# A change to a kernel

A Trainium2 kernel in Tile for eight cores. Each change is traced through the code before it is run; then its result is given, and at the end why.

## The inputs

From the reference program:

~~~python
D_MODEL = 1024
BATCH = 1
SEQ = 1024
DEPTH = 1
DEC_BATCH = 1
DEC_SEQ = 1024
PAST_LEN = 128
HEAD_DIM = 64
HEADS_PER_GROUP = 4
ATTN_PATTERNS = ((128, 1), (512, 4), (2048, 16))
N_ATTN_HEADS = HEADS_PER_GROUP * len(ATTN_PATTERNS)
ATTN_WIDTH = N_ATTN_HEADS * HEAD_DIM
ATTN_OUT_WIDTH = HEADS_PER_GROUP * HEAD_DIM
ROPE_DIM = HEAD_DIM // 4
ROPE_THETA = 500000.0
POOL_WINDOWS = (2, 4, 8, 16)
POOL_WIDTH = D_MODEL // 2
POOL_GROUP = POOL_WIDTH // len(POOL_WINDOWS)
IN_WIDTH = POOL_WIDTH + 3 * ATTN_WIDTH
D_FF = -(-8 * D_MODEL // (3 * 256)) * 256
BLOCK_Q = 64
NORM_EPS = 1e-6
kernel_name = "gated_pool_dilated_attn_encoder"
_drawn_inputs = setup_float32
def setup_float32(seed: int = 0) -> dict:
    key = jax.random.key(0)
    ks = jax.random.split(key, 18)
    f32 = jnp.float32
    def dense(k, shape, fan_in):
        return jax.random.normal(k, shape, f32) * (fan_in ** -0.5)
    def gain(k, shape):
        return 1.0 + 0.05 * jax.random.normal(k, shape, f32)
    return {
        "x_prompt": jax.random.normal(ks[0], (BATCH, SEQ, D_MODEL), f32),
        "x_sample": jax.random.normal(ks[1], (DEC_BATCH, DEC_SEQ, D_MODEL), f32),
        "norm_mix": gain(ks[2], (DEPTH, D_MODEL)),
        "w_in": dense(ks[3], (DEPTH, D_MODEL, IN_WIDTH), D_MODEL),
        "pool_maps": dense(ks[4], (DEPTH, len(POOL_WINDOWS), POOL_GROUP, POOL_GROUP), POOL_GROUP),
        "pool_scale": gain(ks[5], (DEPTH, POOL_WIDTH)),
        "w_up_pool": dense(ks[6], (DEPTH, POOL_WIDTH, D_MODEL), POOL_WIDTH),
        "w_up_attn": dense(ks[7], (DEPTH, ATTN_OUT_WIDTH, D_MODEL), ATTN_OUT_WIDTH),
        "w_gate": dense(ks[8], (DEPTH, D_MODEL, 2 * D_MODEL), D_MODEL),
        "b_gate": 0.02 * jax.random.normal(ks[9], (DEPTH, 2 * D_MODEL), f32),
        "w_out": dense(ks[10], (DEPTH, D_MODEL, D_MODEL), D_MODEL),
        "norm_ffn": gain(ks[11], (DEPTH, D_MODEL)),
        "w_ffn_gate": dense(ks[12], (DEPTH, D_MODEL, D_FF), D_MODEL),
        "w_ffn_up": dense(ks[13], (DEPTH, D_MODEL, D_FF), D_MODEL),
        "w_ffn_down": dense(ks[14], (DEPTH, D_FF, D_MODEL), D_FF),
        "norm_final": gain(ks[15], (D_MODEL,)),
    }
def setup_float32(seed=0):
    import zlib
    import numpy as np
    out = dict(_drawn_inputs(seed))
    spreads = {}
    factors = {'b_gate': 8.0}
    for name, (base, spread) in spreads.items():
        noise = np.random.default_rng([zlib.crc32(name.encode()), seed]).standard_normal(out[name].shape)
        drawn = base * np.exp(spread * noise) if base else spread * noise
        out[name] = __import__('jax').numpy.asarray(drawn.astype(out[name].dtype))
    for name, factor in factors.items():
        out[name] = (out[name] * factor).astype(out[name].dtype)
    return out
def setup_inputs():
    return {k: jnp.asarray(v).astype(jnp.bfloat16) for k, v in setup_float32(0).items()}
~~~

## The kernel

This version passes the check below.

~~~python
import numpy as np
import ml_dtypes
import concourse.bass as bass
from concourse import mybir
from concourse.kernels.custom_comms.mesh import tile_mesh_alltoall_device
from concourse.libnrt import PhysicalAddress, get_dma_mask_from_physical, logical_to_physical_core_id
BF = mybir.dt.bfloat16
F32 = mybir.dt.float32
ACT = mybir.ActivationFunctionType
ALU = mybir.AluOpType
GROUPS = [list(range(8))]
EPS = 1e-6
NEG = -1e30
def input_shard_spec():
    return {}
def _tables():
    half = 8
    inv = (500000.0 ** (-np.arange(half, dtype=np.float32) / half)).astype(np.float32)
    ang = np.arange(1024, dtype=np.float32)[:, None] * inv[None, :]
    cos, sin = np.cos(ang).T, np.sin(ang).T
    c = np.ones((128, 1024), np.float32)
    s = np.zeros((128, 1024), np.float32)
    rot = np.zeros((128, 128), np.float32)
    for b in (0, 64):
        c[b : b + 8] = cos
        c[b + 8 : b + 16] = cos
        s[b : b + 8] = sin
        s[b + 8 : b + 16] = sin
        for e in range(8):
            rot[b + e + 8, b + e] = -1.0
            rot[b + e, b + e + 8] = 1.0
    q = np.arange(128)[:, None]
    k = np.arange(256)[None, :]
    mid = np.where((k >= q) & (k <= q + 128), 0.0, NEG)
    first = np.where(np.abs(k - q) <= 64, 0.0, NEG)
    last = np.where(np.abs(k - 128 - q) <= 64, 0.0, NEG)
    k2 = np.arange(128)[None, :]
    m2 = np.where((q % 2) == (k2 % 2), 0.0, NEG)
    ident = np.eye(128)
    pos = np.arange(1024)
    icnt = np.zeros((4, 1024), np.float32)
    for i, w in enumerate((2, 4, 8, 16)):
        lo = np.clip(pos - w // 2, 0, 1024)
        hi = np.clip(pos + w // 2, 0, 1024)
        icnt[i] = 1.0 / (hi - lo).astype(np.float32)
    bf = ml_dtypes.bfloat16
    return (
        ident.astype(bf),
        np.concatenate([rot, mid, first, last, m2], axis=1).astype(bf),
        np.concatenate([c, s], axis=1).astype(bf),
        icnt,
    )
def kernel(tc, ins, outs):
    nc = tc.nc
    pid = nc.partition_id()
    E = mybir.EngineType
    with tc.manual_schedule(engines={E.PE, E.SP, E.Activation, E.DVE, E.Pool}):
        _body(tc, nc, pid, ins, outs)
def _body(tc, nc, pid, ins, outs):
    hh = pid & 3
    seq = pid >> 2
    idn_np, pack_np, cs_np, icnt_np = _tables()
    idn_d = nc.inline_tensor(idn_np)
    pack_d = nc.inline_tensor(pack_np)
    cs_d = nc.inline_tensor(cs_np)
    icnt_d = nc.inline_tensor(icnt_np)
    w_in = ins["w_in"][0]
    xs_d = (ins["x_prompt"][0], ins["x_sample"][0])
    with (
        tc.sbuf_pool(name="const", bufs=1) as cp,
        tc.sbuf_pool(name="act", bufs=1) as ap,
        tc.sbuf_pool(name="work", bufs=2) as wp,
        tc.sbuf_pool(name="wring", bufs=1) as rp,
        tc.tile_pool(name="dram", bufs=1, space=bass.MemoryType.DRAM) as dp,
        tc.psum_pool(name="ps", bufs=1) as pp,
    ):
        def bank(tag, dt=F32, shape=(128, 512)):
            return pp.tile(list(shape), dt, name="ps" + tag, tag=tag, bufs=2)
        def wtile(nm):
            return rp.tile([128, 4096], BF, name=nm, tag="wring", bufs=7)
        e_ctx = tc.sbuf_pool(name="early", bufs=1)
        ep = e_ctx.__enter__()
        warm = cp.tile([128, 1], F32, name="warm")
        nc.vector.memset(warm[:], 0.0)
        x_seq = [ep.tile([128, 2, 1024], BF, name=f"x_seq{i}", tag=f"X{i}") for i in range(4)]
        def load_x(i0):
            def pair(x):
                for i in (i0, i0 + 1):
                    nc.sync.dma_start(
                        x_seq[i][:], x[256 * i : 256 * i + 256, :].rearrange("(t p) f -> p t f", p=128)
                    )
            with tc.If(seq < 1) as arm:
                pair(xs_d[0])
            with arm.Else():
                pair(xs_d[1])
        load_x(0)
        wqkv = ep.tile([128, 8, 9, 64], BF, name="wqkv", tag="W")
        wq_src = w_in[:, 512:2816].rearrange(
            "(kt p) (t g hd e) -> p kt t g (hd e)", p=128, t=3, g=3, hd=4
        )
        col = hh * 64
        def wq_load(eng, sl, t, g):
            eng.dma_start(wqkv[:, :, sl, :], wq_src[:, :, t, g, bass.ds(col, 64)])
        idn = cp.tile([128, 128], BF, name="idn")
        nc.scalar.dma_start(idn[:], idn_d[:, :])
        ident = idn[:, 0:128]
        vrow = [cp.tile([n, 128], BF, name=f"vrow{n}") for n in (8, 24)]
        nc.scalar.dma_start(vrow[0][:], ins["norm_mix"][0].rearrange("(m p) -> m p", p=128))
        nc.scalar.activation(warm[:], warm[:], ACT.Exp)
        for g in range(3):
            wq_load(nc.sync, 6 + g, 2, g)
        nc.gpsimd.dma_start(vrow[1][0:8, :], ins["norm_ffn"][0].rearrange("(m p) -> m p", p=128))
        nc.gpsimd.dma_start(vrow[1][8:24, :], ins["b_gate"][0].rearrange("(m p) -> m p", p=128))
        load_x(2)
        wq_load(nc.sync, 2, 0, 2)
        wq_load(nc.sync, 3, 1, 2)
        pack = cp.tile([128, 1024], BF, name="pack")
        nc.sync.dma_start(pack[:], pack_d[:, :])
        rotm = pack[:, 0:128]
        m_mid, m_first, m_last = (pack[:, 128 + 256 * i : 384 + 256 * i] for i in range(3))
        m2 = pack[:, 896:1024]
        cs = ep.tile([128, 2048], BF, name="cs")
        nc.sync.dma_start(cs[:], cs_d[:, :])
        wq_load(nc.sync, 0, 0, 0)
        wq_load(nc.sync, 1, 0, 1)
        wq_load(nc.sync, 4, 1, 0)
        wq_load(nc.sync, 5, 1, 1)
        xo = ap.tile([128, 2, 1024], BF, name="xo")
        for a in range(2):
            nc.sync.dma_start(xo[:, a, :], xs_d[a][bass.ds(pid * 128, 128), :])
        wpool = ep.tile([128, 8, 128], BF, name="wpool")
        nc.sync.dma_start(
            wpool[:],
            w_in.rearrange("(kt p) c -> p kt c", p=128)[:, :, bass.ds(hh * 128, 128)],
        )
        icnt = ep.tile([128, 1024], F32, name="icnt")
        nc.sync.dma_start(icnt[:], icnt_d[bass.ds(hh, 1), :].partition_broadcast(128))
        pmap = ep.tile([128, 128], BF, name="pmap")
        nc.sync.dma_start(
            pmap[:],
            ins["pool_maps"][0].rearrange("g c d -> (g c) d")[bass.ds(hh * 128, 128), :],
        )
        pscale = cp.tile([128, 1], BF, name="pscale")
        nc.sync.dma_start(
            pscale[:], ins["pool_scale"].rearrange("o (c u) -> (o c) u", u=1)[bass.ds(hh * 128, 128), :]
        )
        wg_src = ins["w_gate"][0].rearrange("(kt p) c -> p kt c", p=128)
        wg, wo = [], []
        def load_wg(i):
            t = wtile("wg")
            nc.sync.dma_start(
                t[:].rearrange("p (kt c) -> p kt c", kt=8), wg_src[:, :, 512 * i : 512 * i + 512]
            )
            wg.append(t)
        wo_src = ins["w_out"][0].rearrange("(kt p) c -> p kt c", p=128)
        def load_wo(i):
            t = wtile("wo")
            nc.sync.dma_start(
                t[:].rearrange("p (kt c) -> p kt c", kt=8), wo_src[:, :, 512 * i : 512 * i + 512]
            )
            wo.append(t)
        wua = ap.tile([128, 2, 1024], BF, name="wua")
        gfin = cp.tile([128, 1024], BF, name="gfin")
        load_wg(0)
        load_wg(1)
        neghalf = cp.tile([128, 1], F32, name="neghalf")
        nc.gpsimd.memset(neghalf[:], -0.5)
        def rstd(ss_ap):
            v = wp.tile([128, 1], F32, name="rv", tag="rv", bufs=4)
            r = wp.tile([128, 1], F32, name="rr", tag="rr", bufs=4)
            nc.gpsimd.tensor_scalar(v[:], ss_ap, 1.0 / 1024, EPS, op0=ALU.mult, op1=ALU.add)
            nc.gpsimd.tensor_tensor(r[:], v[:], neghalf[:], op=ALU.pow)
            return r
        def sumsq(x_ap, dst):
            junk = wp.tile([128, 1024], BF, name="junk", tag="junk", bufs=2)
            nc.scalar.activation(junk[:, 0 : x_ap.shape[1]], x_ap, ACT.Square, accum_out=dst)
        def diag_of(r):
            d = wp.tile([128, 128], BF, name="diag", tag="diag", bufs=5)
            nc.vector.tensor_scalar(d[:], ident, r[:], None, op0=ALU.mult)
            return d
        def scaled_T(x_ap, d, gT, dst):
            for q in range(2):
                ps = bank("A", F32, (128, 4, 128))
                for kt in range(4):
                    c0 = 128 * (4 * q + kt)
                    nc.tensor.matmul(ps[:, kt, :], lhsT=x_ap[:, c0 : c0 + 128], rhs=d[:], start=True, stop=True)
                nc.vector.tensor_tensor(
                    dst[:, 4 * q : 4 * q + 4, :], ps[:],
                    gT[:, 4 * q : 4 * q + 4].unsqueeze(2).to_broadcast([128, 4, 128]), op=ALU.mult,
                )
        hT = ep.tile([128, 8, 1024], BF, name="hT")
        hO = ap.tile([128, 8, 256], BF, name="hO")
        vtok = ep.tile([128, 8, 3, 64], BF, name="vtok")
        vd = dp.tile([1024, 3, 64], BF, name="vd")
        ss_all = cp.tile([128, 12], F32, name="ss_all")
        gv = cp.tile([128, 32], F32, name="gv")
        gmT, gfT = gv[:, 0:8], gv[:, 8:16]
        bgh = gv[:, 16:32]
        q01 = ep.tile([128, 1024], BF, name="q01")
        k01 = ep.tile([128, 1024], BF, name="k01")
        q2 = ep.tile([64, 1024], BF, name="q2")
        k2 = ep.tile([64, 1024], BF, name="k2")
        def norm_start(i):
            src = x_seq[i // 2][:, i % 2, :] if i < 8 else xo[:, i - 8, :]
            sumsq(src, ss_all[:, i : i + 1])
            return src, diag_of(rstd(ss_all[:, i : i + 1]))
        def vproj(i):
            pv = bank("B")
            for kt in range(8):
                nc.tensor.matmul(
                    pv[:, 0:192], lhsT=hT[:, kt, i * 128 : i * 128 + 128], rhs=wqkv[:, kt, 6:9, :],
                    start=kt == 0, stop=kt == 7,
                )
            nc.scalar.copy(vtok[:, i], pv[:, 0:192].rearrange("p (g e) -> p g e", g=3))
        rope_pending = []
        def qk_mm(hf, c):
            s0 = (0, 4, 2)[c]
            sl = slice(512 * hf, 512 * hf + 512)
            ps = bank("M")
            for kt in range(8):
                nc.tensor.matmul(
                    ps[:], lhsT=wqkv[:, kt, s0 : s0 + 2, :].rearrange("p a e -> p (a e)"), rhs=hT[:, kt, sl],
                    start=kt == 0, stop=kt == 7,
                )
            qb = ep.tile([128, 512], BF, name="qb", tag="qb", bufs=2)
            nc.scalar.copy(qb[:], ps[:])
            rope_pending.append((hf, c, qb))
        def rope():
            hf, c, qb = rope_pending.pop(0)
            sl = slice(512 * hf, 512 * hf + 512)
            pr = bank("C")
            nc.tensor.matmul(pr[:], lhsT=rotm, rhs=qb[:], start=True, stop=True)
            t1 = ep.tile([128, 512], BF, name="t1", tag="t1", bufs=2)
            t2 = ep.tile([128, 512], BF, name="t2", tag="t2", bufs=2)
            nc.vector.tensor_tensor(t1[:], qb[:], cs[:, sl], op=ALU.mult)
            nc.vector.tensor_tensor(t2[:], pr[:], cs[:, 1024 + 512 * hf : 1536 + 512 * hf], op=ALU.mult)
            if c == 2:
                nc.vector.tensor_tensor(q2[:, sl], t1[0:64], t2[0:64], op=ALU.add)
                nc.vector.tensor_tensor(k2[:, sl], t1[64:128], t2[64:128], op=ALU.add)
            else:
                nc.vector.tensor_tensor((q01, k01)[c][:, sl], t1[:], t2[:], op=ALU.add)
        vflat = vd[:].rearrange("n g e -> n (g e)")
        def vstore(hf):
            nc.sync.dma_start(
                vflat[512 * hf : 512 * hf + 512, :].rearrange("(t p) c -> p t c", p=128),
                vtok[:, 4 * hf : 4 * hf + 4].rearrange("p t g e -> p t (g e)"),
            )
        ones = ep.tile([128, 512], BF, name="ones")
        nc.gpsimd.memset(ones[:], 1.0)
        st = [norm_start(i) for i in range(4)]
        gps = bank("B", BF, (128, 1024))
        nc.tensor.transpose(gps[:, 0:8], vrow[0][:], ident[0:8, 0:8])
        nc.vector.tensor_copy(gmT, gps[:, 0:8])
        after = {
            5: [lambda: qk_mm(0, 2)],
            6: [rope, lambda: qk_mm(0, 0)],
            7: [rope, lambda: qk_mm(0, 1)],
        }
        for i in range(8):
            src, d = st.pop(0)
            scaled_T(src, d, gmT, hT[:, :, i * 128 : i * 128 + 128])
            if i + 4 < 10:
                st.append(norm_start(i + 4))
            if i > 0:
                vproj(i - 1)
            if i == 4:
                vstore(0)
                load_wg(2)
            for fn in after.get(i, ()):
                fn()
        gps = bank("A", BF, (128, 1024))
        nc.tensor.transpose(gps[:, 0:24], vrow[1][:], ident[0:24, 0:24])
        nc.vector.tensor_copy(gfT, gps[:, 0:8])
        nc.vector.tensor_scalar(bgh, gps[:, 8:24], 0.5, None, op0=ALU.mult)
        vproj(7)
        vstore(1)
        v0 = ep.tile([128, 7, 64], BF, name="v0")
        nc.gpsimd.tensor_copy(v0[0:64], vtok[64:128, 0:7, 0, :])
        nc.gpsimd.tensor_copy(v0[64:128], vtok[0:64, 1:8, 0, :])
        v2 = ep.tile([128, 8, 64], BF, name="v2")
        nc.sync.dma_start(v2[:], vd[:, 2, :].rearrange("(i c) e -> i c e", c=8))
        v1 = ep.tile([128, 4, 2, 64], BF, name="v1")
        for b in range(2):
            nc.sync.dma_start(
                v1[:, :, b, :], vd[512 * b : 512 * b + 512, 1, :].rearrange("(p r) e -> p r e", r=4)
            )
        load_wg(3)
        wup = wtile("wup")
        nc.sync.dma_start(
            wup[:].rearrange("p (kt c) -> p kt c", kt=4),
            ins["w_up_pool"][0].rearrange("(kt p) c -> p kt c", p=128),
        )
        nc.sync.dma_start(wua[:], ins["w_up_attn"][0].rearrange("(kt p) c -> p kt c", p=128))
        load_wo(0)
        load_wo(1)
        nc.sync.dma_start(gfin[:], ins["norm_final"][:].unsqueeze(0).partition_broadcast(128))
        qk_mm(1, 2)
        rope()
        src, d = st.pop(0)
        scaled_T(src, d, gmT, hO[:, :, 0:128])
        qk_mm(1, 0)
        rope()
        src, d = st.pop(0)
        scaled_T(src, d, gmT, hO[:, :, 128:256])
        qk_mm(1, 1)
        u = ep.tile([128, 1024], F32, name="u", tag="X1")
        cum = ep.tile([128, 1048], F32, name="cum", tag="X0")
        nc.vector.memset(cum[:, 0:9], 0.0)
        pscale_f = cp.tile([128, 1], F32, name="pscale_f")
        nc.vector.tensor_copy(pscale_f[:], pscale[:])
        def pool_mm(hf):
            ps = bank("M")
            for kt in range(8):
                nc.tensor.matmul(
                    ps[:], lhsT=wpool[:, kt, :], rhs=hT[:, kt, 512 * hf : 512 * hf + 512],
                    start=kt == 0, stop=kt == 7,
                )
            nc.scalar.copy(u[:, 512 * hf : 512 * hf + 512], ps[:])
        def pool_scan(hf):
            nc.vector.tensor_tensor_scan(
                cum[:, 9 + 512 * hf : 521 + 512 * hf], ones[:], u[:, 512 * hf : 512 * hf + 512],
                initial=0.0 if hf == 0 else cum[:, 520:521], op0=ALU.mult, op1=ALU.add,
            )
        pool_mm(0)
        rope()
        rope()
        pool_mm(1)
        w2 = nc.s_assert_within(
            ((hh & 1) + 1) * (((hh >> 1) * 3) + 1), 1, 8,
            skip_runtime_bounds_check_because="a power of two picked by two bits of the core index",
        )
        w2c = nc.s_assert_within(8 - w2, 0, 7, skip_runtime_bounds_check_because="w2 is 1 to 8")
        df = ep.tile([128, 1024], F32, name="df", tag="X2")
        pooled = ep.tile([128, 1024], BF, name="pooled")
        def pool_tail():
            nc.vector.tensor_copy(cum[:, 1033:1041], cum[:, 1032:1033].to_broadcast([128, 8]))
        def pool_diff(hf):
            sl = slice(512 * hf, 512 * hf + 512)
            nc.vector.tensor_tensor(
                df[:, sl], cum[:, bass.ds(w2 + (8 + 512 * hf), 512)], cum[:, bass.ds(w2c + 512 * hf, 512)],
                op=ALU.subtract,
            )
        def pool_mean(hf):
            sl = slice(512 * hf, 512 * hf + 512)
            nc.vector.tensor_tensor(df[:, sl], df[:, sl], icnt[:, sl], op=ALU.mult)
        def pool_sub(hf):
            sl = slice(512 * hf, 512 * hf + 512)
            nc.vector.tensor_tensor(pooled[:, sl], df[:, sl], u[:, sl], op=ALU.subtract)
        mixp = ep.tile([128, 8, 128], BF, name="mixp")
        def pool_map(hf):
            ps = bank("M")
            nc.tensor.matmul(ps[:], lhsT=pmap[:], rhs=pooled[:, 512 * hf : 512 * hf + 512], start=True, stop=True)
            nc.scalar.activation(
                mixp[:, 4 * hf : 4 * hf + 4, :].rearrange("p t c -> p (t c)"), ps[:], ACT.Copy, scale=pscale_f[:]
            )
        th = ap.tile([128, 16, 256], BF, name="th")
        ga = ap.tile([128, 8, 256], BF, name="ga")
        pmx = ap.tile([128, 8, 128], BF, name="pmx")
        def gate(m):
            wv = wg[m // 4][:].rearrange("p (kt c) -> p kt c", kt=8)
            ps = bank("M")
            for kt in range(8):
                nc.tensor.matmul(
                    ps[:, 0:256], lhsT=wv[:, kt, 128 * (m % 4) : 128 * (m % 4) + 128], rhs=hO[:, kt, :],
                    start=kt == 0, stop=kt == 7,
                )
            nc.scalar.activation(th[:, m, :], ps[:, 0:256], ACT.Tanh, bias=bgh[:, m : m + 1], scale=0.5)
        def a_up(m):
            wupv = wup[:].rearrange("p (kt c) -> p kt c", kt=4)
            pmv = pmx[:].rearrange("p (a g) t -> p g a t", a=2)
            ps = bank("MC"[m % 2])
            for kt in range(4):
                nc.tensor.matmul(
                    ps[:, 0:256], lhsT=wupv[:, kt, 128 * m : 128 * m + 128], rhs=pmv[:, kt],
                    start=kt == 0, stop=kt == 3,
                )
            nc.vector.scalar_tensor_tensor(
                ga[:, m, :], th[:, m, :], 1.0, ps[:, 0:256], op0=ALU.add, op1=ALU.mult
            )
        og = [ep.tile([128, 8, 66], F32, name=f"og{g}") for g in range(3)]
        jobs = []
        q2v = q2[:].rearrange("e (i c) -> e c i", c=8)
        k2v = k2[:].rearrange("e (i c) -> e c i", c=8)
        for c in range(8):
            jobs.append((2, c, q2v[:, c], k2v[:, c], m2, [v2[:, c, :]]))
        q1v = q01[64:128, :].rearrange("e (j r) -> e r j", r=4)
        k1v = k01[64:128, :].rearrange("e (j r) -> e r j", r=4)
        for r in range(4):
            for b in range(2):
                jobs.append(
                    (1, r * 2 + b, q1v[:, r, 128 * b : 128 * b + 128], k1v[:, r, :], (m_first, m_last)[b],
                     [v1[:, r, 0, :], v1[:, r, 1, :]])
                )
        for i in range(8):
            q_ap = q01[0:64, 128 * i : 128 * i + 128]
            if i == 0:
                jobs.append((0, i, q_ap, k01[0:64, 0:256], m_first, [vtok[:, 0, 0, :], vtok[:, 1, 0, :]]))
            elif i == 7:
                jobs.append((0, i, q_ap, k01[0:64, 768:1024], m_last, [vtok[:, 6, 0, :], vtok[:, 7, 0, :]]))
            else:
                jobs.append(
                    (0, i, q_ap, k01[0:64, 128 * i - 64 : 128 * i + 192], m_mid, [v0[:, i - 1, :], v0[:, i, :]])
                )
        pes, pTs = {}, {}
        po_now = [None]
        def at_S(j):
            g, t, q_ap, k_ap, mask, _ = jobs[j]
            n = mask.shape[1]
            ps = bank("B")
            nc.tensor.matmul(ps[:, 0:n], lhsT=q_ap, rhs=k_ap, start=True, stop=True)
            sm = ep.tile([128, 256], F32, name="sm", tag="sm", bufs=3)
            nm = og[g][:, t, 65:66]
            nc.vector.tensor_tensor_reduce(
                sm[:, 0:n], ps[:, 0:n], mask, scale=-0.125, scalar=1e38, op0=ALU.add, op1=ALU.min, accum_out=nm
            )
            pe = ep.tile([128, 256], BF, name="pe", tag="pe", bufs=3)
            nc.scalar.activation(
                pe[:, 0:n], sm[:, 0:n], ACT.Exp, bias=nm, scale=-1.0, accum_out=og[g][:, t, 64:65]
            )
            pes[j] = pe
        def at_T(j):
            n = len(jobs[j][5])
            pe = pes.pop(j)
            tp = bank("A", BF, (128, 8, 128))
            for i in range(n):
                nc.tensor.transpose(tp[:, i, :], pe[:, 128 * i : 128 * i + 128], ident)
            pT = ep.tile([128, 2, 128], BF, name="pT", tag="pT", bufs=3)
            nc.vector.tensor_copy(pT[:, 0:n, :], tp[:, 0:n, :])
            pTs[j] = pT
        def at_AV(j):
            g, t, _, _, _, vs = jobs[j]
            pT = pTs.pop(j)
            if j % 4 == 0:
                po_now[0] = bank("C", F32, (128, 4, 64))
            po = po_now[0]
            for i, v in enumerate(vs):
                nc.tensor.matmul(po[:, j % 4, :], lhsT=pT[:, i, :], rhs=v, start=i == 0, stop=i == len(vs) - 1)
            if j % 4 == 3:
                nc.scalar.copy(og[g][:, t - 3 : t + 1, 0:64], po[:])
        scr = [None, dp.tile([1024, 66], F32, name="scr1"), dp.tile([1024, 66], F32, name="scr2")]
        tg = [og[0], ep.tile([128, 8, 66], F32, name="t1g"), ep.tile([128, 8, 66], F32, name="t2g")]
        def to_tokens(g):
            if g == 2:
                nc.sync.dma_start(scr[2][:].rearrange("(i c) e -> i c e", c=8), og[2][:])
            else:
                s1v = scr[1][:].rearrange("(b p r) e -> p r b e", b=2, r=4)
                o1v = og[1][:].rearrange("p (r b) e -> p r b e", b=2)
                for b in range(2):
                    nc.sync.dma_start(s1v[:, :, b, :], o1v[:, :, b, :])
            nc.sync.dma_start(tg[g][:], scr[g][:].rearrange("(t p) e -> p t e", p=128))
        m12 = ep.tile([128, 8, 66], F32, name="m12")
        def combine(xs, out_nm, out_den, out_o, n, last):
            V = nc.vector
            w = wp.tile([128, 2, 8], F32, name="cw", tag="cw", bufs=3)
            dd = wp.tile([128, 2, 8], F32, name="cd", tag="cd", bufs=3)
            big = ep.tile([128, 2, 8, 64], F32, name="big", tag="big", bufs=2)
            def weights():
                V.tensor_tensor(out_nm, xs[0][2], xs[1][2], op=ALU.min)
                for i in range(2):
                    V.tensor_tensor(w[:, i, 0:n], out_nm, xs[i][2], op=ALU.subtract)
                nc.scalar.activation(w[:, :, 0:n], w[:, :, 0:n], ACT.Exp)
            def den():
                for i in range(2):
                    V.tensor_tensor(dd[:, i, 0:n], w[:, i, 0:n], xs[i][1], op=ALU.mult)
                V.tensor_tensor(out_den, dd[:, 0, 0:n], dd[:, 1, 0:n], op=ALU.add)
                if last:
                    V.reciprocal(out_den, out_den)
                    for i in range(2):
                        V.tensor_tensor(w[:, i, 0:n], w[:, i, 0:n], out_den, op=ALU.mult)
            def scale(i):
                V.tensor_tensor(
                    big[:, i, 0:n], xs[i][0], w[:, i, 0:n].unsqueeze(2).to_broadcast([128, n, 64]), op=ALU.mult
                )
            def add():
                V.tensor_tensor(out_o, big[:, 0, 0:n], big[:, 1, 0:n], op=ALU.add)
            return [weights, den, lambda: scale(0), lambda: scale(1), add]
        def parts_of(t, lo, hi):
            return (t[:, lo:hi, 0:64], t[:, lo:hi, 64], t[:, lo:hi, 65])
        mrg = ep.tile([128, 8, 64], BF, name="mrg")
        fin = ep.tile([128, 2, 8], F32, name="fin")
        def pre_merge():
            return combine(
                [parts_of(tg[1], 0, 8), parts_of(tg[2], 0, 8)],
                m12[:, :, 65], m12[:, :, 64], m12[:, :, 0:64], 8, False,
            )
        def merge(hf):
            lo, hi = 4 * hf, 4 * hf + 4
            return combine(
                [parts_of(tg[0], lo, hi), parts_of(m12, lo, hi)],
                fin[:, 0, lo:hi], fin[:, 1, lo:hi], mrg[:, lo:hi, :], 4, True,
            )
        fg_src = ins["w_ffn_gate"][0].rearrange("(kt p) c -> p kt c", p=128)
        fu_src = ins["w_ffn_up"][0].rearrange("(kt p) c -> p kt c", p=128)
        fgu = []
        def load_fgu(j):
            t = wtile("fgu")
            tv = t[:].rearrange("p (u kt c) -> p u kt c", u=2, kt=8)
            first = nc.sync.dma_start(tv[:, 0], fg_src[:, :, 256 * j : 256 * j + 256])
            nc.sync.dma_start(tv[:, 1], fu_src[:, :, 256 * j : 256 * j + 256])
            fgu.append(tv)
            return first
        def a2a_pool():
            tile_mesh_alltoall_device(tc, pmx[:], mixp[:], replica_groups=GROUPS)
        NJ = len(jobs)
        side = {
            1: [lambda: pool_scan(0)],
            2: [lambda: pool_scan(1)],
            3: [pool_tail, lambda: pool_diff(0)],
            4: [lambda: pool_mean(0)],
            5: [lambda: pool_sub(0)],
            6: [lambda: pool_diff(1)],
            7: [lambda: pool_mean(1)],
            8: [lambda: pool_sub(1)],
            9: [lambda: pool_map(0), lambda: pool_map(1), a2a_pool],
            10: [lambda: to_tokens(2), lambda: load_fgu(0)],
            18: [lambda: to_tokens(1), lambda: load_fgu(1)],
        }
        pm = pre_merge()
        for k in range(5):
            side[22 + k] = [pm[k]]
        gates = list(range(16))
        for j in range(NJ + 3):
            if j < NJ:
                at_S(j)
            if 0 <= j - 2 < NJ:
                at_T(j - 2)
            if 0 <= j - 3 < NJ:
                at_AV(j - 3)
            if j != 9 and j % 2 == 0 and len(gates) > 2 or j % 6 == 1:
                gate(gates.pop(0))
            for fn in side.get(j, ()):
                fn()
            if j == NJ + 2:
                m0, m1 = merge(0), merge(1)
                for fn in m0:
                    fn()
        while gates:
            gate(gates.pop(0))
        for fn in m1:
            fn()
        mrv = ap.tile([128, 8, 64], BF, name="mrv")
        tile_mesh_alltoall_device(tc, mrv[:], mrg[:], replica_groups=GROUPS)
        e_ctx.__exit__(None, None, None)
        l_ctx = tc.sbuf_pool(name="late", bufs=1, reuse_waits="tile")
        lp = l_ctx.__enter__()
        fd_src = ins["w_ffn_down"][0].rearrange("(ft p) c -> p ft c", p=128)
        fd = []
        for m in range(8):
            a_up(m)
        mT = ap.tile([128, 2, 256], BF, name="mT")
        tp = bank("A", BF, (128, 8, 128))
        for a in range(2):
            for kt in range(2):
                nc.tensor.transpose(
                    tp[:, kt * 2 + a, :],
                    mrv[:, 4 * a + 2 * kt : 4 * a + 2 * kt + 2, :].rearrange("p s e -> p (s e)"),
                    ident,
                )
        mT_copy = nc.vector.tensor_copy(mT[:].rearrange("p k t -> p (k t)"), tp[:, 0:4, :].rearrange("p a t -> p (a t)"))
        for j in range(2, 11):
            first = load_fgu(j)
            if j == 2:
                tc.add_manual_dep(
                    first.ins, mT_copy.ins.name,
                    mybir.DependencyInfo(mybir.DependencyClass.Sync, mybir.DependencyReason.DATA),
                    reason="the exchange goes first on the DMA engines",
                )
        for j in range(6):
            n = 4 if j < 5 else 2
            t = lp.tile([128, n, 1024], BF, name=f"fd{j}")
            nc.sync.dma_start(t[:], fd_src[:, 4 * j : 4 * j + n, :])
            fd.append(t)
        mixT = lp.tile([128, 8, 256], BF, name="mixT")
        for m in range(8):
            ps = bank("MC"[m % 2])
            for kt in range(2):
                nc.tensor.matmul(
                    ps[:, 0:256], lhsT=wua[:, kt, 128 * m : 128 * m + 128], rhs=mT[:, kt, :],
                    start=kt == 0, stop=kt == 1,
                )
            gb = wp.tile([128, 256], BF, name="gb", tag="gb", bufs=3)
            nc.vector.scalar_tensor_tensor(
                gb[:], th[:, 8 + m, :], 1.0, ps[:, 0:256], op0=ALU.add, op1=ALU.mult
            )
            nc.vector.tensor_tensor(mixT[:, m, :], gb[:], ga[:, m, :], op=ALU.add)
        x2 = lp.tile([128, 2, 1024], F32, name="x2")
        x2b = lp.tile([128, 2, 1024], BF, name="x2b")
        h2T = lp.tile([128, 8, 256], BF, name="h2T")
        sf = cp.tile([128, 2, 3], F32, name="sf")
        dg = []
        def w_out(a, hf, kts, ps):
            wv = wo[hf][:].rearrange("p (kt c) -> p kt c", kt=8)
            for kt in kts:
                nc.tensor.matmul(
                    ps[:], lhsT=mixT[:, kt, 128 * a : 128 * a + 128], rhs=wv[:, kt, :],
                    start=kt == 0, stop=kt == 7,
                )
        def resid(a, hf, ps):
            sl = slice(512 * hf, 512 * hf + 512)
            for dst in (x2b, x2):
                nc.vector.scalar_tensor_tensor(
                    dst[:, a, sl], ps[:], 0.5, xo[:, a, sl], op0=ALU.mult, op1=ALU.add
                )
            sumsq(x2b[:, a, sl], sf[:, a, hf : hf + 1])
        def norm2(a):
            nc.gpsimd.tensor_tensor(sf[:, a, 2:3], sf[:, a, 0:1], sf[:, a, 1:2], op=ALU.add)
            dg.append(diag_of(rstd(sf[:, a, 2:3])))
        for hf in range(2):
            ps = bank("MC"[hf])
            w_out(0, hf, range(8), ps)
            resid(0, hf, ps)
        norm2(0)
        ps = bank("M")
        w_out(1, 0, range(8), ps)
        resid(1, 0, ps)
        ps = bank("C")
        w_out(1, 1, range(4), ps)
        scaled_T(x2b[:, 0, :], dg[0], gfT, h2T[:, :, 0:128])
        w_out(1, 1, range(4, 8), ps)
        resid(1, 1, ps)
        norm2(1)
        actT = lp.tile([128, 22, 256], BF, name="actT")
        def ffn_block(f, t0, t1):
            n = t1 - t0
            tv = fgu[f // 2]
            cl = slice(128 * (f % 2), 128 * (f % 2) + 128)
            pg = bank("MC"[f % 2])
            for w in range(2):
                for kt in range(8):
                    nc.tensor.matmul(
                        pg[:, 256 * w : 256 * w + n], lhsT=tv[:, w, kt, cl], rhs=h2T[:, kt, t0:t1],
                        start=kt == 0, stop=kt == 7,
                    )
            sg = wp.tile([128, 256], BF, name="sg", tag="sg", bufs=3)
            nc.scalar.activation(sg[:, 0:n], pg[:, 0:n], ACT.Silu)
            nc.vector.tensor_tensor(actT[:, f, t0:t1], pg[:, 256 : 256 + n], sg[:, 0:n], op=ALU.mult)
        for f in range(4):
            if f == 3:
                scaled_T(x2b[:, 1, :], dg[1], gfT, h2T[:, :, 128:256])
            ffn_block(f, 0, 128)
        for f in range(4):
            ffn_block(f, 128, 256)
        for f in range(4, 22):
            ffn_block(f, 0, 256)
        evs = [wtile("every")[:].rearrange("p (r f) -> p r f", r=8) for _ in range(4)]
        def gather_to_first(cc, a, y):
            got = cc.sems[a]
            for arm in tc.SwitchCoreId([mybir.EngineType.Pool], n=256):
                lg, node = arm.logical, arm.node_id_4
                rank = lg % 8
                phys = [logical_to_physical_core_id(lg - rank + r, node, trn_type="TRN2") for r in range(8)]
                masks = [get_dma_mask_from_physical(phys[r], phys[0]) for r in range(8)]
                to = PhysicalAddress.from_phys(phys[0], node_id=node)
                for hf in range(2):
                    cc.remote_dma(
                        evs[2 * a + hf][:, rank, :], y[:, 512 * hf : 512 * hf + 512],
                        remote_sem=got, pid=to.pnc, routing_id=to.rid, dma_engine_mask=masks[rank],
                    )
                if rank == 0:
                    n = sum(bin(m).count("1") for m in masks)
                    cc.wait_inc(got, 2 * n, acquire=evs[2 * a : 2 * a + 2])
            for hf in range(2):
                nc.sync.dma_start(
                    outs[a][0].rearrange("(r p) f -> p r f", p=128)[:, :, 512 * hf : 512 * hf + 512],
                    evs[2 * a + hf], cond=pid < 1, bounds_check="skip_entire_dma",
                )
        def down(cc, a, cuts):
            x3 = lp.tile([128, 1024], F32, name="x3", tag="x3", bufs=1)
            xg = lp.tile([128, 1024], F32, name="xg", tag="xg", bufs=1)
            y = wp.tile([128, 1024], BF, name="y", tag="y", bufs=2)
            s3 = wp.tile([128, 4], F32, name="s3", tag="s3", bufs=2)
            for i, (c0, c1) in enumerate(cuts):
                sl = slice(c0, c1)
                ps = bank("MC"[i % 2])
                for f in range(22):
                    nc.tensor.matmul(
                        ps[:, 0 : c1 - c0], lhsT=actT[:, f, 128 * a : 128 * a + 128], rhs=fd[f // 4][:, f % 4, sl],
                        start=f == 0, stop=f == 21,
                    )
                nc.vector.tensor_tensor(x3[:, sl], ps[:, 0 : c1 - c0], x2[:, a, sl], op=ALU.add)
                sumsq(x3[:, sl], s3[:, i : i + 1])
                nc.vector.tensor_tensor(xg[:, sl], x3[:, sl], gfin[:, sl], op=ALU.mult)
                if i:
                    nc.vector.tensor_tensor(s3[:, i : i + 1], s3[:, i - 1 : i], s3[:, i : i + 1], op=ALU.add)
            r = rstd(s3[:, len(cuts) - 1 : len(cuts)])
            nc.scalar.activation(y[:, 0:512], xg[:, 0:512], ACT.Copy, scale=r[:])
            nc.vector.tensor_scalar(y[:, 512:1024], xg[:, 512:1024], r[:], None, op0=ALU.mult)
            gather_to_first(cc, a, y)
        with tc.collective(replica_groups=GROUPS, sems=2, shared_outs=evs) as cc:
            down(cc, 0, [(0, 512), (512, 1024)])
            down(cc, 1, [(0, 512), (512, 768), (768, 1024)])
        l_ctx.__exit__(None, None, None)
~~~

## The check

Each version is built for the chip and then run in the instruction-level simulator with its race detector on. The run must end, and the outputs must be finite and agree with the reference within bounds. A version can fail by a data race, a semaphore race, a deadlock, NaN or inf, wrong values, a read of memory that it has not written, or a refusal by the build. The simulator fills memory that was never written with NaN and refuses most reads of bytes that still belong to an earlier tile. Tile gives a tile its slot at its first write; tiles of one tag take their slots in the order in which the code first writes them, while other ready work may be reordered; a deadlock over slots is found when the kernel is built.

## Change 1, to the kernel above

~~~diff
--- before.py
+++ after.py
@@ -82,6 +82,8 @@
         ep = e_ctx.__enter__()
         warm = cp.tile([128, 1], F32, name="warm")
         nc.vector.memset(warm[:], 0.0)
+        wz = cp.tile([128, 512], BF, name="wz")
+        nc.vector.memset(wz[:], 0.0)
         x_seq = [ep.tile([128, 2, 1024], BF, name=f"x_seq{i}", tag=f"X{i}") for i in range(4)]
         def load_x(i0):
             def pair(x):
@@ -248,6 +250,9 @@
         ones = ep.tile([128, 512], BF, name="ones")
         nc.gpsimd.memset(ones[:], 1.0)
         st = [norm_start(i) for i in range(4)]
+        wps = bank("M")
+        for _ in range(14):
+            nc.tensor.matmul(wps[:], lhsT=wz[:, 0:128], rhs=wz[:], start=True, stop=True)
         gps = bank("B", BF, (128, 1024))
         nc.tensor.transpose(gps[:, 0:8], vrow[0][:], ident[0:8, 0:8])
         nc.vector.tensor_copy(gmT, gps[:, 0:8])
@@ -374,10 +379,12 @@
                     ps[:, 0:256], lhsT=wupv[:, kt, 128 * m : 128 * m + 128], rhs=pmv[:, kt],
                     start=kt == 0, stop=kt == 3,
                 )
-            nc.vector.scalar_tensor_tensor(
-                ga[:, m, :], th[:, m, :], 1.0, ps[:, 0:256], op0=ALU.add, op1=ALU.mult
-            )
-        og = [ep.tile([128, 8, 66], F32, name=f"og{g}") for g in range(3)]
+            a_sb = wp.tile([128, 256], BF, name="a_sb", tag="a_sb", bufs=3)
+            nc.scalar.copy(a_sb[:], ps[:, 0:256])
+            nc.gpsimd.tensor_scalar(ga[:, m, :], th[:, m, :], 1.0, None, op0=ALU.add)
+            nc.gpsimd.tensor_tensor(ga[:, m, :], ga[:, m, :], a_sb[:], op=ALU.mult)
+        prt = ep.tile([128, 4, 8, 66], F32, name="prt")
+        og = [prt[:, 0], *(ep.tile([128, 8, 66], F32, name=f"og{g}")[:] for g in (1, 2))]
         jobs = []
         q2v = q2[:].rearrange("e (i c) -> e c i", c=8)
         k2v = k2[:].rearrange("e (i c) -> e c i", c=8)
@@ -421,9 +428,9 @@
         def at_T(j):
             n = len(jobs[j][5])
             pe = pes.pop(j)
-            tp = bank("A", BF, (128, 8, 128))
+            tp = bank("A", F32, (128, 4, 128))
             for i in range(n):
-                nc.tensor.transpose(tp[:, i, :], pe[:, 128 * i : 128 * i + 128], ident)
+                nc.tensor.matmul(tp[:, i, :], lhsT=pe[:, 128 * i : 128 * i + 128], rhs=ident, start=True, stop=True)
             pT = ep.tile([128, 2, 128], BF, name="pT", tag="pT", bufs=3)
             nc.vector.tensor_copy(pT[:, 0:n, :], tp[:, 0:n, :])
             pTs[j] = pT
@@ -438,57 +445,52 @@
             if j % 4 == 3:
                 nc.scalar.copy(og[g][:, t - 3 : t + 1, 0:64], po[:])
         scr = [None, dp.tile([1024, 66], F32, name="scr1"), dp.tile([1024, 66], F32, name="scr2")]
-        tg = [og[0], ep.tile([128, 8, 66], F32, name="t1g"), ep.tile([128, 8, 66], F32, name="t2g")]
+        tg = [og[0], prt[:, 3], prt[:, 1]]
         def to_tokens(g):
             if g == 2:
-                nc.sync.dma_start(scr[2][:].rearrange("(i c) e -> i c e", c=8), og[2][:])
+                nc.sync.dma_start(scr[2][:].rearrange("(i c) e -> i c e", c=8), og[2])
             else:
                 s1v = scr[1][:].rearrange("(b p r) e -> p r b e", b=2, r=4)
-                o1v = og[1][:].rearrange("p (r b) e -> p r b e", b=2)
+                o1v = og[1].rearrange("p (r b) e -> p r b e", b=2)
                 for b in range(2):
                     nc.sync.dma_start(s1v[:, :, b, :], o1v[:, :, b, :])
-            nc.sync.dma_start(tg[g][:], scr[g][:].rearrange("(t p) e -> p t e", p=128))
-        m12 = ep.tile([128, 8, 66], F32, name="m12")
-        def combine(xs, out_nm, out_den, out_o, n, last):
+            nc.sync.dma_start(tg[g], scr[g][:].rearrange("(t p) e -> p t e", p=128))
+        mrg = ep.tile([128, 8, 64], BF, name="mrg")
+        def combine(s0, lo, hi, last):
             V = nc.vector
+            n = hi - lo
+            pair = prt[:, s0 : s0 + 2, lo:hi]
+            out = prt[:, 2, lo:hi]
             w = wp.tile([128, 2, 8], F32, name="cw", tag="cw", bufs=3)
             dd = wp.tile([128, 2, 8], F32, name="cd", tag="cd", bufs=3)
+            mx = wp.tile([128, 8], F32, name="cm", tag="cm", bufs=3)
             big = ep.tile([128, 2, 8, 64], F32, name="big", tag="big", bufs=2)
             def weights():
-                V.tensor_tensor(out_nm, xs[0][2], xs[1][2], op=ALU.min)
-                for i in range(2):
-                    V.tensor_tensor(w[:, i, 0:n], out_nm, xs[i][2], op=ALU.subtract)
+                nm = mx[:, 0:n] if last else out[:, :, 65]
+                V.tensor_tensor(nm, pair[:, 0, :, 65], pair[:, 1, :, 65], op=ALU.min)
+                V.tensor_tensor(
+                    w[:, :, 0:n], nm.unsqueeze(1).to_broadcast([128, 2, n]), pair[:, :, :, 65], op=ALU.subtract
+                )
                 nc.scalar.activation(w[:, :, 0:n], w[:, :, 0:n], ACT.Exp)
             def den():
-                for i in range(2):
-                    V.tensor_tensor(dd[:, i, 0:n], w[:, i, 0:n], xs[i][1], op=ALU.mult)
-                V.tensor_tensor(out_den, dd[:, 0, 0:n], dd[:, 1, 0:n], op=ALU.add)
+                V.tensor_tensor(dd[:, :, 0:n], w[:, :, 0:n], pair[:, :, :, 64], op=ALU.mult)
+                dsum = mx[:, 0:n] if last else out[:, :, 64]
+                V.tensor_tensor(dsum, dd[:, 0, 0:n], dd[:, 1, 0:n], op=ALU.add)
                 if last:
-                    V.reciprocal(out_den, out_den)
-                    for i in range(2):
-                        V.tensor_tensor(w[:, i, 0:n], w[:, i, 0:n], out_den, op=ALU.mult)
-            def scale(i):
+                    V.reciprocal(dsum, dsum)
+                    V.tensor_tensor(
+                        w[:, :, 0:n], w[:, :, 0:n], dsum.unsqueeze(1).to_broadcast([128, 2, n]), op=ALU.mult
+                    )
+            def scale():
                 V.tensor_tensor(
-                    big[:, i, 0:n], xs[i][0], w[:, i, 0:n].unsqueeze(2).to_broadcast([128, n, 64]), op=ALU.mult
+                    big[:, :, 0:n], pair[:, :, :, 0:64],
+                    w[:, :, 0:n].unsqueeze(3).to_broadcast([128, 2, n, 64]), op=ALU.mult,
                 )
             def add():
-                V.tensor_tensor(out_o, big[:, 0, 0:n], big[:, 1, 0:n], op=ALU.add)
-            return [weights, den, lambda: scale(0), lambda: scale(1), add]
-        def parts_of(t, lo, hi):
-            return (t[:, lo:hi, 0:64], t[:, lo:hi, 64], t[:, lo:hi, 65])
-        mrg = ep.tile([128, 8, 64], BF, name="mrg")
-        fin = ep.tile([128, 2, 8], F32, name="fin")
-        def pre_merge():
-            return combine(
-                [parts_of(tg[1], 0, 8), parts_of(tg[2], 0, 8)],
-                m12[:, :, 65], m12[:, :, 64], m12[:, :, 0:64], 8, False,
-            )
-        def merge(hf):
-            lo, hi = 4 * hf, 4 * hf + 4
-            return combine(
-                [parts_of(tg[0], lo, hi), parts_of(m12, lo, hi)],
-                fin[:, 0, lo:hi], fin[:, 1, lo:hi], mrg[:, lo:hi, :], 4, True,
-            )
+                V.tensor_tensor(
+                    mrg[:, lo:hi] if last else out[:, :, 0:64], big[:, 0, 0:n], big[:, 1, 0:n], op=ALU.add
+                )
+            return [weights, den, scale, add]
         fg_src = ins["w_ffn_gate"][0].rearrange("(kt p) c -> p kt c", p=128)
         fu_src = ins["w_ffn_up"][0].rearrange("(kt p) c -> p kt c", p=128)
         fgu = []
@@ -515,10 +517,10 @@
             10: [lambda: to_tokens(2), lambda: load_fgu(0)],
             18: [lambda: to_tokens(1), lambda: load_fgu(1)],
         }
-        pm = pre_merge()
-        for k in range(5):
-            side[22 + k] = [pm[k]]
+        for k, fn in enumerate(combine(0, 0, 4, False)):
+            side[23 + k] = [fn]
         gates = list(range(16))
+        gate_at = {1, 4, 6, 9, 11, 13, 15, 18, 19, 21, 23, 25}
         for j in range(NJ + 3):
             if j < NJ:
                 at_S(j)
@@ -526,17 +528,11 @@
                 at_T(j - 2)
             if 0 <= j - 3 < NJ:
                 at_AV(j - 3)
-            if j != 9 and j % 2 == 0 and len(gates) > 2 or j % 6 == 1:
+            if j in gate_at:
                 gate(gates.pop(0))
             for fn in side.get(j, ()):
                 fn()
-            if j == NJ + 2:
-                m0, m1 = merge(0), merge(1)
-                for fn in m0:
-                    fn()
-        while gates:
-            gate(gates.pop(0))
-        for fn in m1:
+        for fn in (*combine(0, 4, 8, False), *combine(2, 0, 8, True)):
             fn()
         mrv = ap.tile([128, 8, 64], BF, name="mrv")
         tile_mesh_alltoall_device(tc, mrv[:], mrg[:], replica_groups=GROUPS)
@@ -545,6 +541,8 @@
         lp = l_ctx.__enter__()
         fd_src = ins["w_ffn_down"][0].rearrange("(ft p) c -> p ft c", p=128)
         fd = []
+        while gates:
+            gate(gates.pop(0))
         for m in range(8):
             a_up(m)
         mT = ap.tile([128, 2, 256], BF, name="mT")
@@ -582,7 +580,7 @@
             nc.vector.scalar_tensor_tensor(
                 gb[:], th[:, 8 + m, :], 1.0, ps[:, 0:256], op0=ALU.add, op1=ALU.mult
             )
-            nc.vector.tensor_tensor(mixT[:, m, :], gb[:], ga[:, m, :], op=ALU.add)
+            (nc.gpsimd if m % 2 else nc.vector).tensor_tensor(mixT[:, m, :], gb[:], ga[:, m, :], op=ALU.add)
         x2 = lp.tile([128, 2, 1024], F32, name="x2")
         x2b = lp.tile([128, 2, 1024], BF, name="x2b")
         h2T = lp.tile([128, 8, 256], BF, name="h2T")
@@ -643,32 +641,36 @@
         for f in range(4, 22):
             ffn_block(f, 0, 256)
         evs = [wtile("every")[:].rearrange("p (r f) -> p r f", r=8) for _ in range(4)]
-        def gather_to_first(cc, a, y):
-            got = cc.sems[a]
+        for ev in evs[2:4]:
+            nc.gpsimd.memset(ev, 0.0)
+        rall = cp.tile([128, 8], F32, name="rall")
+        nc.vector.memset(rall[:], 0.0)
+        def to_first(cc, got, pieces, total=0, acquire=()):
+            n_all = 0
             for arm in tc.SwitchCoreId([mybir.EngineType.Pool], n=256):
                 lg, node = arm.logical, arm.node_id_4
                 rank = lg % 8
                 phys = [logical_to_physical_core_id(lg - rank + r, node, trn_type="TRN2") for r in range(8)]
                 masks = [get_dma_mask_from_physical(phys[r], phys[0]) for r in range(8)]
                 to = PhysicalAddress.from_phys(phys[0], node_id=node)
-                for hf in range(2):
+                for dst, src in pieces:
                     cc.remote_dma(
-                        evs[2 * a + hf][:, rank, :], y[:, 512 * hf : 512 * hf + 512],
-                        remote_sem=got, pid=to.pnc, routing_id=to.rid, dma_engine_mask=masks[rank],
+                        dst(rank), src, remote_sem=got, pid=to.pnc, routing_id=to.rid, dma_engine_mask=masks[rank]
                     )
-                if rank == 0:
-                    n = sum(bin(m).count("1") for m in masks)
-                    cc.wait_inc(got, 2 * n, acquire=evs[2 * a : 2 * a + 2])
-            for hf in range(2):
-                nc.sync.dma_start(
-                    outs[a][0].rearrange("(r p) f -> p r f", p=128)[:, :, 512 * hf : 512 * hf + 512],
-                    evs[2 * a + hf], cond=pid < 1, bounds_check="skip_entire_dma",
-                )
+                n_all = len(pieces) * sum(bin(m).count("1") for m in masks)
+                if rank == 0 and acquire:
+                    cc.wait_inc(got, total + n_all, acquire=acquire)
+            return total + n_all
+        def store(a, hf, r0, r1):
+            nc.sync.dma_start(
+                outs[a][0].rearrange("(r p) f -> p r f", p=128)[:, r0:r1, 512 * hf : 512 * hf + 512],
+                evs[2 * a + hf][:, r0:r1, :], cond=pid < 1, bounds_check="skip_entire_dma",
+            )
         def down(cc, a, cuts):
             x3 = lp.tile([128, 1024], F32, name="x3", tag="x3", bufs=1)
-            xg = lp.tile([128, 1024], F32, name="xg", tag="xg", bufs=1)
-            y = wp.tile([128, 1024], BF, name="y", tag="y", bufs=2)
+            xg = lp.tile([128, 1024], BF if a else F32, name=f"xg{a}")
             s3 = wp.tile([128, 4], F32, name="s3", tag="s3", bufs=2)
+            total = 0
             for i, (c0, c1) in enumerate(cuts):
                 sl = slice(c0, c1)
                 ps = bank("MC"[i % 2])
@@ -682,11 +684,37 @@
                 nc.vector.tensor_tensor(xg[:, sl], x3[:, sl], gfin[:, sl], op=ALU.mult)
                 if i:
                     nc.vector.tensor_tensor(s3[:, i : i + 1], s3[:, i - 1 : i], s3[:, i : i + 1], op=ALU.add)
+                if a:
+                    ev, d0 = evs[2 * a + c0 // 512], c0 % 512
+                    total = to_first(
+                        cc, cc.sems[1], [(lambda r: ev[:, r, d0 : d0 + c1 - c0], xg[:, sl])], total
+                    )
             r = rstd(s3[:, len(cuts) - 1 : len(cuts)])
-            nc.scalar.activation(y[:, 0:512], xg[:, 0:512], ACT.Copy, scale=r[:])
-            nc.vector.tensor_scalar(y[:, 512:1024], xg[:, 512:1024], r[:], None, op0=ALU.mult)
-            gather_to_first(cc, a, y)
-        with tc.collective(replica_groups=GROUPS, sems=2, shared_outs=evs) as cc:
+            if a == 0:
+                y = wp.tile([128, 1024], BF, name="y", tag="y", bufs=1)
+                nc.scalar.activation(y[:, 0:512], xg[:, 0:512], ACT.Copy, scale=r[:])
+                nc.vector.tensor_scalar(y[:, 512:1024], xg[:, 512:1024], r[:], None, op0=ALU.mult)
+                to_first(
+                    cc, cc.sems[0],
+                    [(lambda k, hf=hf: evs[hf][:, k, :], y[:, 512 * hf : 512 * hf + 512]) for hf in range(2)],
+                    0, evs[0:2],
+                )
+                for hf in range(2):
+                    store(0, hf, 0, 8)
+                return
+            to_first(
+                cc, cc.sems[1], [(lambda k: rall[:, k : k + 1], r[:])], total, [*evs[2:4], rall[:]]
+            )
+            for r0 in (0, 4):
+                for hf in range(2):
+                    for k in range(r0, r0 + 4):
+                        ev = evs[2 + hf][:, k, :]
+                        if k % 4 == 3:
+                            nc.scalar.activation(ev, ev, ACT.Copy, scale=rall[:, k : k + 1])
+                        else:
+                            nc.vector.tensor_scalar(ev, ev, rall[:, k : k + 1], None, op0=ALU.mult)
+                    store(1, hf, r0, r0 + 4)
+        with tc.collective(replica_groups=GROUPS, sems=2, shared_outs=[*evs, rall[:]]) as cc:
             down(cc, 0, [(0, 512), (512, 1024)])
             down(cc, 1, [(0, 512), (512, 768), (768, 1024)])
         l_ctx.__exit__(None, None, None)
~~~

### Trace

1. Hunks in order.
 - `wz` [128,512] BF in `cp`, memset by VectorE; 14 matmuls into a bank of tag M.
 - `a_up`: PSUM to `a_sb` (tag a_sb, 3 buffers) on ScalarE, then two GpSimd ops into `ga`.
 - `prt` [128,4,8,66] holds og[0], tg[2], the partial merge and tg[1]; `og`/`tg` become APs.
 - `at_T`: identity matmuls into an F32 bank A.
 - `combine(s0, lo, hi, last)` with new tag cm; side entries 23 to 26.
 - `gate_at` has 12 entries; four gates move past `e_ctx.__exit__`.
 - `mixT` odd m on GpSimd.
 - `evs[2:4]` and `rall` zeroed; `to_first`, `store`; output 1 travels unscaled in BF, scaled at the receiver; `cc.sems[1]` takes four sends per core.

2. Warm-up. `wz` is fully written before the PE reads it. Each matmul has `start=True`, output [128,512] F32, one bank. `wps` has no reader, and the next users of M follow in PE order. Both operands start at partition 0.

3. `at_T`. Is the new tile legal? 4·128·4 = 2048 bytes, one bank. For n=2, i=0 and i=1 write disjoint columns. The second `start=True` clears bits, not data, as the Trainium skill's PSUM page states, and nothing accumulates later. Values of `pe` are BF times 1.0, so the copy into `pT` is exact.

4. `prt` lifetimes. Does combine(0,0,4) at j=23 read og[0] rows 0..3 in time? Group 0 jobs are 16..23. `at_S(19)` runs at j=19 and writes columns 64, 65; `at_AV(19)` runs at j=22 and copies rows 0..3. So j=23 follows. tg[2] = `prt[:, 1]` is filled by `to_tokens(2)` at j=10, where `at_AV(7)` has just copied og[2] rows 4..7. tg[1] = `prt[:, 3]` comes at j=18, after `at_AV(15)`. The four steps land on 23, 24, 25, 26; range(27) ends at 26. `at_AV(23)` is at j=26, so the tail call combine(0,4,8) sees rows 4..7.

5. Final combine: s0=2 pairs `prt[:, 2]` (partial) and `prt[:, 3]` (group 1). Column 65 of slot 2 is written by `nm`, 64 by `dsum`, 0..63 by `add`, for 0:4 and 4:8. All read bytes exist. In the last call `mx` holds nm, then dsum; `w` was already formed from nm, so the overwrite is ordered by VectorE dependences. The first two `mx` tiles are never written, so they take no slot.

6. Operand shapes. `pair[:, :, :, 0:64]` has free steps 528, 66, 1: three free dims, matching w's 8, 1, 0 and big's. The skill describes three 3-D patterns for that layout with partitions counted apart, so it fits. All start at partition 0. `mrg[:, lo:hi]` is [128,8,64] against `big[:, 0, 0:8]`.

7. big, cw have 2 and 3 slots for three calls. The third big waits for the first's `add` at j=26, earlier in the VectorE stream. No cycle.

8. Gates and wring. Slots 0..6 are wg0, wg1, wg2, wg3, wup, wo0, wo1. `load_fgu(0)` at j=10 needs gates 0..3: j=1, 4, 6, 9. `load_fgu(1)` at j=18 needs gates 4..7: 11, 13, 15, 18, the gate coming before side work. Gates 8..11 run at 19, 21, 23, 25. Gates 12..15 run before `a_up`, and fgu2 onward are written after `mT_copy`. `th[:, 8+m]` for m=7 is gate 15, before its reader. No load precedes the reader that frees it.

9. `a_up` on GpSimd. No PSUM operand: `th`, `ga`, `a_sb` are SBUF. Could the a_sb slots lock? The fourth copy waits for GpSimd's first product, which may sit behind the second exchange. That exchange needs only `mrg` from each core, produced before any `a_up`. PE then stalls on banks M/C, but nothing in the exchange needs those. The internals of the exchange are not printed; no printed line closes a cycle. `ga` into VectorE or GpSimd for `mixT` is a tracked dependence.

10. Space, early phase, bytes per partition. ep: X0..X3 16480, W 9216, cs 4096, wpool 2048, icnt 4096, pmap 256, hT 16384, vtok 3072, q/k 8192, qb 2048, t1/t2 4096, ones 1024, v0/v1/v2 2944, pooled and mixp 4096, prt 8448, og1/og2 4224, sm 3072, pe and pT 3072, big 8192, mrg 1024: 106080. ap 28672. wring 57344. cp about 6250 with wz and rall. wp: junk 4096, diag 1280, cw/cd/cm 480, gb 1536, sg 1536, a_sb 1536, y 2048, small about 350: 12862. Sum about 211200 against about 208 KiB (about 212,800). Growth is 1024+1536+96+32−2048−64, near 576. It fits by about 1.6 KiB; scratch inside the collective is unseen. The late phase is smaller than ep: about 87 KiB.

11. `evs` slots. The memsets first write evs[2], evs[3], so these take slots 4 and 5 (fgu4, fgu5 released after f=11); evs[0] and evs[1] get 6 and 0. Every core writes in that order, so addresses agree.

12. Could a peer's send land before core 0's memset? Both memsets precede `tc.collective(... shared_outs=[*evs, rall[:]])`, which lists every remotely written range; the entry must already hold peers off until core 0's earlier readers of these slots finish. The handshake's code is not printed; the listing is the line that closes this.

13. Semaphore 1. With n the popcount sum: totals go 0, n, 2n, 3n; the last call waits for 3n+n=4n. Three cuts plus r is four sends per core, each worth its mask's popcount, as in the old 2·n. `acquire` is empty in the first three, so there is one wait only. sems[0] waits for 2n with two pieces. `total` comes from the last arm; the masks depend on chip-relative positions, and the printed code gives no sign they differ.

14. Lambdas. `lambda r: ev[:, r, d0 : d0 + c1 - c0]` is called at once inside `to_first`, so late binding is harmless. Cuts: evs[2] 0..512, evs[3] 0..256, evs[3] 256..512 (768 % 512 = 256). Full coverage. xg1 is BF, equal to ev's dtype; rall and r are F32. Column slices of xg are not rewritten after sending.

15. Receiver. The wait acquires `[*evs[2:4], rall[:]]`, so ScalarE/VectorE scaling follows it on core 0. On other cores `ev` and `rall` hold memset zeros: no NaN. Stores follow the scaling of rows r0..r0+4; 0:4 and 4:8 cover all. The extra BF rounding is about 2^-9, tolerable. The 4-byte rall writes are below 512 bytes, where the skill mentions read-modify-write; the destination words are distinct.

16. Weighing: no certain fault found. The riskiest new access is the remote write into zeroed `evs[2:4]` and `rall`, closed by `shared_outs` and the 4n wait; next the tight space sum. The forecast is a pass.

Verdict before the run: it passes the check (chance of passing: 80 in 100).

### Result

The version passed the check.

## Why change 1 passed

A near version read memory that it had not written, or went out of bounds:

~~~text
concourse.bass_interp.WorkerFailure: Worker process crashed during simulation: 2 (exit code 1), 3 (exit code 1), 6 (exit code 1), 7 (exit code 1), 8 (exit code 1)
Worker 2 raised RuntimeError: Attempt to read data for sbuf tensor every_2020 (id: 278) accessed memory that's potentially conflicting with
- fgu_1327 (line 80, id: 215)
(The other workers' errors are in this exception's `raised`, and on stderr.)
~~~

From that version to this one:

~~~diff
--- before.py
+++ after.py
@@ -642,4 +642,6 @@
             ffn_block(f, 0, 256)
         evs = [wtile("every")[:].rearrange("p (r f) -> p r f", r=8) for _ in range(4)]
+        for ev in evs[2:4]:
+            nc.gpsimd.memset(ev, 0.0)
         rall = cp.tile([128, 8], F32, name="rall")
         nc.vector.memset(rall[:], 0.0)
~~~

The easiest place to break is the receiver's scaling. `nc.scalar.activation(ev, ev, ACT.Copy, scale=rall[:, k : k + 1])` and the `nc.vector.tensor_scalar` beside it stand outside `SwitchCoreId`, so all eight cores read `evs[2:4]`. The sends, however, all go to `phys[0]`, and `wait_inc` is declared only under `rank == 0`. On the other seven cores nothing remote ever fills those tiles.

They are `wtile` tiles in ring slots that fgu tiles held before. `for ev in evs[2:4]: nc.gpsimd.memset(ev, 0.0)` is the only write there before the read, and it makes the bytes belong to `every`. `nc.vector.memset(rall[:], 0.0)` likewise writes the scale before it is read.

The near version lacks only that loop, and its message fits: reading `every_2020` met bytes of `fgu_1327`. The reading instruction is not named, but only the scaling and the stores read `every` tiles, and the stores of `evs[0:2]` read theirs without a memset in the version that passed; that leaves the scaling. The rule, a refused read of bytes still belonging to an earlier tile, comes from the stated check.

In the passing kernel before the change, `evs` was read only by the store with `cond=pid < 1`, and nothing scaled it locally. On core 0 the acquire list `[*evs[2:4], rall[:]]` holds the scaling until all four sends per core are counted. `wait_inc` only declares that count and holds no engine itself; on the other cores the join of the arms makes up the count, so the scaling there runs with nothing received.

On a chip the near version's other cores would likely only scale stale bytes that the condition never stores; not run.

The trace in hindsight. The forecast was right. Step 15 decided it: "On other cores `ev` and `rall` hold memset zeros"; step 16 then ranked the remote write first and credited `shared_outs` and the count, not the memset.

Step 8, "No load precedes the reader that frees it", is false: `for j in range(2, 11)` writes `load_fgu(5)` and `load_fgu(6)` before the `w_out` calls that free wo0 and wo1, and 7 to 10 before `ffn_block` frees fgu0 to fgu3. No cycle follows, since those readers need none of the waiting loads.

Step 10, "about 87 KiB": the late pool is 87040 bytes, 85 KiB.

Steps 9, 12 and 13 rested on unprinted exchange, entry and mask code; the pass settles space, and it settles these doubts for the simulator only.

To carry over. When a receiver-only result gets a local compute step that every core runs, check that each non-receiving core has written those tiles itself before reading them, especially in reused ring slots.
